# A change to a kernel

A Trainium2 kernel in Tile. Each change is traced through the code before it is run; then its result is given, and at the end why.

## The inputs

From the reference program:

~~~python
D_MODEL = 1024
BATCH = 1
SEQ = 512
DEPTH = 1
GRID_W = 64
CTX_LEN = 256
D_MIX = D_MODEL
RET_HEADS = 4
RET_WIDTH = D_MIX // 2
RET_DK = RET_WIDTH // RET_HEADS
RET_DV = RET_WIDTH // RET_HEADS
GLA_HEADS = 4
GLA_WIDTH = D_MIX - RET_WIDTH
GLA_DV = GLA_WIDTH // GLA_HEADS
GLA_DK = GLA_DV // 2
GLA_RANK = 16
GLA_GATE_NORM = 16.0
CHUNK = 64
ROPE_BASE = 10000.0
N_KEYS = 128
N_EXPERTS = N_KEYS * N_KEYS
PEER_HEADS = 8
PEER_TOPK = 16
PEER_DQ = 256
PEER_BLOCK = 128
N_MOD = 6
EPS = 1e-6
IN_SIZES = (RET_WIDTH, RET_WIDTH, RET_WIDTH, RET_WIDTH,
            GLA_HEADS * GLA_DK, GLA_HEADS * GLA_DK, GLA_WIDTH, GLA_WIDTH,
            GLA_RANK, GLA_RANK)
IN_COLS = sum(IN_SIZES)
kernel_name = "hymba_retention_gla_peer_dit"
F32 = jnp.float32
_drawn_inputs = setup_inputs
def setup_inputs(seed: int = 0) -> dict:
    key = jax.random.key(seed)
    ks = jax.random.split(key, 24)
    def nrm(k, shape, s):
        return jax.random.normal(k, shape, F32) * s
    base_logit = jnp.asarray(np.log(2.0 ** (5 + np.arange(RET_HEADS)) - 1.0), F32)[None, :]
    return {
        "x": nrm(ks[0], (BATCH, SEQ, D_MODEL), 1.0),
        "c": nrm(ks[1], (BATCH, D_MODEL), 1.0),
        "ctx": nrm(ks[2], (BATCH, CTX_LEN, D_MODEL), 1.0),
        "c_ctx": nrm(ks[3], (D_MODEL,), 1.0),
        "w_mod": nrm(ks[4], (DEPTH, D_MODEL, N_MOD * D_MODEL), 0.5 * D_MODEL ** -0.5),
        "b_mod": nrm(ks[5], (DEPTH, N_MOD * D_MODEL), 0.02),
        "norm1_w": 1.0 + nrm(ks[6], (DEPTH, D_MODEL), 0.02),
        "norm2_w": 1.0 + nrm(ks[7], (DEPTH, D_MODEL), 0.02),
        "w_in": nrm(ks[8], (DEPTH, D_MODEL, IN_COLS), D_MODEL ** -0.5),
        "ret_decay_f": base_logit + nrm(ks[9], (DEPTH, RET_HEADS), 0.05),
        "ret_decay_b": base_logit + nrm(ks[10], (DEPTH, RET_HEADS), 0.05),
        "gla_gk_up_f": nrm(ks[11], (DEPTH, GLA_RANK, GLA_HEADS * GLA_DK), GLA_RANK ** -0.5),
        "gla_gk_bias_f": nrm(ks[12], (DEPTH, GLA_HEADS * GLA_DK), 0.1),
        "gla_gk_up_b": nrm(ks[13], (DEPTH, GLA_RANK, GLA_HEADS * GLA_DK), GLA_RANK ** -0.5),
        "gla_gk_bias_b": nrm(ks[14], (DEPTH, GLA_HEADS * GLA_DK), 0.1),
        "w_out": nrm(ks[15], (DEPTH, D_MIX, D_MODEL), D_MIX ** -0.5),
        "peer_w_q": nrm(ks[16], (DEPTH, D_MODEL, PEER_HEADS * PEER_DQ), D_MODEL ** -0.5),
        "peer_k1": nrm(ks[17], (DEPTH, PEER_HEADS, N_KEYS, PEER_DQ // 2), (PEER_DQ // 2) ** -0.5),
        "peer_k2": nrm(ks[18], (DEPTH, PEER_HEADS, N_KEYS, PEER_DQ // 2), (PEER_DQ // 2) ** -0.5),
        "peer_down": nrm(ks[19], (DEPTH, N_EXPERTS, D_MODEL), D_MODEL ** -0.5),
        "peer_up": nrm(ks[20], (DEPTH, N_EXPERTS, D_MODEL), 0.5),
        "norm_f_w": 1.0 + nrm(ks[21], (D_MODEL,), 0.02),
    }
def setup_inputs(seed=0):
    import zlib
    import numpy as np
    out = dict(_drawn_inputs(seed))
    spreads = {}
    factors = {'norm1_w': 5.008,
     'norm2_w': 4.359,
     'gla_gk_bias_f': 7.261,
     'gla_gk_up_b': 2.714,
     'gla_gk_bias_b': 7.12,
     'norm_f_w': 2.741}
    for name, (base, spread) in spreads.items():
        noise = np.random.default_rng([zlib.crc32(name.encode()), seed]).standard_normal(out[name].shape)
        drawn = base * np.exp(spread * noise) if base else spread * noise
        out[name] = __import__('jax').numpy.asarray(drawn.astype(out[name].dtype))
    for name, factor in factors.items():
        out[name] = (out[name] * factor).astype(out[name].dtype)
    return out
~~~

## The kernel

This version passes the check below. Parts that the changes do not touch are left out, as marked.

~~~python
from contextlib import ExitStack
import numpy as np
import concourse.bass as bass
import concourse.tile as tile
from concourse import mybir
from concourse.masks import make_identity
F32 = mybir.dt.float32
F32R = mybir.dt.float32r
F16 = mybir.dt.float16
I32 = mybir.dt.int32
U32 = mybir.dt.uint32
AF = mybir.ActivationFunctionType
ALU = mybir.AluOpType
AX = mybir.AxisListType
P = 128
D = 1024
KT = 8
L = 512
LC = 256
H = 8
NEG = -3.0e38
EPS = 1e-6
GS = 1024.0
NB = 128
ROWS = ((0, 1, 16, 0), (1, 1, 8, 16), (2, 2, 5, 24), (4, 4, 3, 34), (8, 8, 1, 46))
NCAND = 54
ROWS8 = ((0, 1, 8, 0, 0, 0), (1, 1, 4, 8, 16, 0), (2, 2, 2, 12, 24, 5), (4, 4, 1, 16, 34, 3))
NC8 = 20
TB = 16
PG = P
NT = L - PG
NS = H * 16
TG = 32
AHEAD = (3, 4, 4, 4, 4, 4, 4, 4, 4, 4, 4, 4, 4, 4, 4, 4)
NTURN, NLEFT = 8, 12
DOTS_H, DOTS_G = 8, 40
def body(nc, tc, a, out, dbg=None):
    V, S, G, T, Y = nc.vector, nc.scalar, nc.gpsimd, nc.tensor, nc.sync
    MUL, ADD, SUB = ALU.mult, ALU.add, ALU.subtract
    es = ExitStack()
    def pool(name, bufs=1, **kw):
        return tc.tile_pool(name=name, bufs=bufs, **kw)
    def open_pool(name, bufs=1, **kw):
        return es.enter_context(pool(name, bufs, **kw))
# ... lines 45 to 47 left out
    psum = front.enter_context(pool("psf", space=bass.MemoryType.PSUM))
    banks = {"px": 4, "pc": 2, "ps": 2}
    def ps(name, tag="ps"):
        return psum.tile([P, 512], F32, tag=tag, name=name, bufs=banks[tag])
    def show(name, ap):
        if dbg is not None and name in dbg:
            Y.dma_start(dbg[name], ap)
    def mm3(o, ah, al, bh, bl, start, stop):
        T.matmul(o, ah, bh, start=start, stop=False)
        T.matmul(o, ah, bl, start=False, stop=False)
        T.matmul(o, al, bh, start=False, stop=stop)
    def split(hi, lo, src):
        S.activation(hi, src, AF.Copy)
        V.tensor_tensor(lo, src, hi.bitcast(F32), SUB)
    ident = cst.tile([P, P], F32, name="ident")
    make_identity(nc, ident)
    ones = cst.tile([P, P], F32, name="ones")
    V.memset(ones, 1.0)
    onesd = cst.tile([P, 1], F32, name="onesd")
    V.memset(onesd, 1.0 / D)
    onesh = cst.tile([P, 1], F32, name="onesh")
    V.memset(onesh, 1.0 / P)
    epsc = cst.tile([P, 1], F32, name="epsc")
    V.memset(epsc, EPS)
    onec = cst.tile([P, 1], F32, name="onec")
    V.memset(onec, 1.0)
    bmod = cst.tile([P, 48], F32, name="bmod")
    norms = cst.tile([P, 3, KT], F32, name="norms")
    modx = cst.tile([P, 48], F32, name="modx")
    modc = cst.tile([P, 16], F32, name="modc")
    a1x = cst.tile([P, KT], F32, name="a1x")
    a1c = cst.tile([P, KT], F32, name="a1c")
    a2x = cst.tile([P, KT], F32, name="a2x")
    g2s = cst.tile([P, KT], F32, name="g2s")
    g2d = drp.tile([KT, P], F32, name="g2d")
    fe = front.enter_context(pool("fe"))
    wk = front.enter_context(pool("wk", 2))
    early = ExitStack()
    ea = early.enter_context(pool("ea"))
    eps = ExitStack()
    def tmp_tile(name, n=L):
        return wk.tile([P, n], F32, tag="t", name=name, bufs=4)
    ctxT = ea.tile([P, KT, LC], F32, name="ctxT")
    xs = fe.tile([P, KT, L], F32, tag="og", name="xs")
    sx = fe.tile([P, D], F32, name="sx")
    scol = ea.tile([P, KT, 32], F32, name="scol")
    G.memset(scol, 0.0)
    ccol = ea.tile([P, KT, 2], F32, name="ccol")
    Y.dma_start(ccol, a["c_col"])
    Y.dma_start(bmod, a["bmodT"])
    Y.dma_start(norms, a["norms"])
    S.activation(scol[:, :, 0:2], ccol, AF.Silu)
    for k in range(0, KT, 2):
        Y.dma_start(xs[:, k:k + 2], a["xT"][:, k:k + 2])
    Y.dma_start(ctxT, a["ctxT"])
    wmas = []
    def wma_load():
        wmas.append(ea.tile([P, KT, 256], F32, name="wma", bufs=5))
        Y.dma_start(wmas[-1], a["wmoda"][len(wmas) - 1])
    wr0 = []
    def win0_load():
        wr0.append(wk.tile([P, 2, 512], F32, tag="wr", name="wr", bufs=3))
        Y.dma_start(wr0[-1], a["win"][0, len(wr0) - 1])
    wlr = wk.tile([P, KT, P], F32, tag="wr", name="wlr", bufs=3)
    wma_load()
    Y.dma_start(wlr, a["wlr"])
    win0_load()
    for i in range(3):
        wma_load()
    win0_load()
    def mod_later(j):
        wm = wk.tile([P, D], F32, tag="wr", name="wm", bufs=3)
        Y.dma_start(wm, a["wmodT"][j])
        V.scalar_tensor_tensor(wm, wm, 1.0, sx, MUL, MUL, accum_out=modx[:, j:j + 1])
    later = list(range(16, 48))
    def mods_step(n):
        for _ in range(n):
            if later:
                mod_later(later.pop(0))
    hxh = fe.tile([P, KT, L], F32R, name="hxh")
    hxl = fe.tile([P, KT, L], F32R, name="hxl")
    hch = fe.tile([P, KT, LC], F32R, tag="hch", name="hch")
    hcl = fe.tile([P, KT, LC], F32R, tag="hcl", name="hcl")
    def sumsq(acc, src, sq, first):
        if first:
            S.activation(acc, src, AF.Square)
        else:
            S.activation(sq, src, AF.Square)
            V.tensor_add(acc, acc, sq)
    def meansq(pt, terms):
        nc_ = terms[0].shape[-1] // P
        for i, sq in enumerate(terms):
            for c in range(nc_):
                T.matmul(pt[:, c:c + 1], sq[:, c * P:(c + 1) * P], onesd, start=(i == 0 and c == 0),
                         stop=(i == len(terms) - 1 and c == nc_ - 1))
    def sqrt_ahead(after):
        S.activation(cst.tile([P, 1], F32, tag="ahead", name="ahead"), after, AF.Sqrt, scale=0.0, bias=epsc)
    def inverse_rms(r, pt):
        S.activation(r, pt[:, :r.shape[-1]], AF.Sqrt, bias=epsc)
        V.reciprocal(r, r)
    def spread(pb, r, dg):
        nc_ = r.shape[-1]
        V.tensor_tensor(dg.rearrange("p (c j) -> p c j", j=P), ident[:, None, :].to_broadcast([P, nc_, P]),
                        r[:, :, None].to_broadcast([P, nc_, P]), MUL)
        T.matmul(pb[:, :nc_ * P], ones, dg, start=True, stop=True)
    def rstd(dst, pt, pb, dg, name):
        n = dst.shape[-1]
        r = cst.tile([P, n // P], F32, name=name)
        inverse_rms(r, pt)
        spread(pb, r, dg)
        S.activation(dst, pb[:, :n], AF.Copy)
        return dst
    sqrt_ahead(scol[:, 0, 0:1])
    sel = ea.tile([P, 2], F32, name="sel")
    V.tensor_reduce(sel, ident.rearrange("p (j c) -> p c j", j=4)[:, 0:2], AX.X, ADD)
    pmx = ps("pmx", "pc")
    def mod_first(k):
        for i in range(KT):
            j = 32 * (i % 4)
            T.matmul(pmx[j:j + 32, :256], scol[:, i], wmas[k][:, i], start=(i < 4), stop=(i >= 4))
        rma = ea.tile([P, 256], F32, name="rma", bufs=2)
        S.activation(rma, pmx[:, :256], AF.Copy)
        for c in range(2):
            T.matmul(pmx[:, 256 + 2 * c:258 + 2 * c], rma[:, c * P:(c + 1) * P], sel, start=True, stop=True)
        pm = pmx[:, 256:260].rearrange("p (s r) -> p s r", r=2)
        for r, m, o in ((1, modc, a1c), (0, modx, a1x)):
            V.tensor_tensor(m[:, k:k + 9:8], pm[:, :, r], bmod[:, k:k + 9:8], ADD)
            V.scalar_tensor_tensor(o[:, k:k + 1], m[:, 8 + k:9 + k], 1.0, norms[:, 0, k:k + 1], ADD, MUL)
    rsd = {}
    def rms_first(name, src, n):
        s2 = src.rearrange("p (a b) t -> p a (b t)", b=L // n)
        acc = ea.tile([P, L], F32, name="acc" + name)
        for k in range(KT * n // L):
            sumsq(acc, s2[:, k], k and tmp_tile("sq"), k == 0)
        pt = ps("ms")
        meansq(pt, [acc[:, i:i + n] for i in range(0, L, n)])
        rsd[name] = rstd(ea.tile([P, n], F32, name="rs" + name), pt, ps("rb", "px"), tmp_tile("dg", n), "r1" + name)
    rms_first("x", xs, L)
    mod_first(0)
    rms_first("c", ctxT, LC)
    def wpiece(src):
        wr = wk.tile([P, 2, 512], F32, tag="wr", name="wr", bufs=3)
        Y.dma_start(wr, src)
        return halves(wr)
    def halves(wr):
        wh = wk.tile([P, 2, 512], F32R, name="wh")
        wl = wk.tile([P, 2, 512], F32R, name="wl")
        split(wh, wl, wr)
        return wh, wl
    def group_start(ctx_cols):
        return [ps(f"px{i}", "px") for i in range(4)], [ps(f"pc{i}", "pc") for i in range(2)] if ctx_cols else None
    def group_piece(g, kp, px, pc, transposed, ctx_cols):
        wh, wl = wpiece(a["win"][g, kp])
        for kk in range(2):
            k = 2 * kp + kk
            st, sp = k == 0, k == KT - 1
            for i in range(4):
                s = slice(i * P, (i + 1) * P)
                if transposed:
                    mm3(px[i], wh[:, kk, s], wl[:, kk, s], hxh[:, k], hxl[:, k], st, sp)
                else:
                    mm3(px[i], hxh[:, k, s], hxl[:, k, s], wh[:, kk], wl[:, kk], st, sp)
            if ctx_cols:
                cs = slice(*ctx_cols)
                n = ctx_cols[1] - ctx_cols[0]
                for i in range(2):
                    s = slice(i * P, (i + 1) * P)
                    mm3(pc[i][:, :n], hch[:, k, s], hcl[:, k, s], wh[:, kk, cs], wl[:, kk, cs], st, sp)
    def group(g, transposed, ctx_cols=None):
        px, pc = group_start(ctx_cols)
        for kp in range(4):
            group_piece(g, kp, px, pc, transposed, ctx_cols)
            mods_step(2)
        return px, pc
    wlh = ea.tile([P, KT, P], F32R, name="wlh")
    wll = ea.tile([P, KT, P], F32R, name="wll")
    split(wlh, wll, wlr)
    plx, plc = ps("plx"), ps("plc")
    px = [ps(f"px{i}", "px") for i in range(4)]
    pc2 = ps("pc", "pc")
    pc = [pc2[:, :256], pc2[:, 256:]]
    whl = halves(wr0[0])
    for k in range(KT):
        kk = k % 2
        wh, wl = whl
        for src, n, a1, md, rs, hh, hl in ((ctxT, LC, a1c, modc, rsd["c"], hch, hcl), (xs, L, a1x, modx, rsd["x"], hxh, hxl)):
            tmp = tmp_tile("tmp")
            V.scalar_tensor_tensor(tmp[:, :n], src[:, k], a1[:, k:k + 1], rs[:, :n], MUL, MUL)
            S.activation(hh[:, k], tmp[:, :n], AF.Identity, bias=md[:, k:k + 1])
            V.scalar_tensor_tensor(hl[:, k], tmp[:, :n], md[:, k:k + 1], hh[:, k].bitcast(F32), ADD, SUB)
        if k + 4 < KT:
            wma_load()
        if k % 2 and k + 3 < KT:
            win0_load()
        if k + 1 < KT:
            mod_first(k + 1)
        mm3(plc[:, :LC], wlh[:, k], wll[:, k], hch[:, k], hcl[:, k], k == 0, k == KT - 1)
        mm3(plx, wlh[:, k], wll[:, k], hxh[:, k], hxl[:, k], k == 0, k == KT - 1)
        for i in range(4):
            s = slice(i * P, (i + 1) * P)
            mm3(px[i], wh[:, kk, s], wl[:, kk, s], hxh[:, k], hxl[:, k], k == 0, k == KT - 1)
        if k % 2 and k + 1 < KT:
            whl = halves(wr0[(k + 1) // 2])
        for i in range(2):
            s = slice(i * P, (i + 1) * P)
            mm3(pc[i], hch[:, k, s], hcl[:, k, s], wh[:, kk, 256:], wl[:, kk, 256:], k == 0 and i == 0, k == KT - 1 and i == 1)
    Y.dma_start(sx, a["c_row"].partition_broadcast(P))
    S.activation(sx, sx, AF.Silu)
    early.close()
    mixs = ExitStack()
    mx = mixs.enter_context(pool("mx"))
    lrT = mx.tile([64, L + LC], F32, tag="lr", name="lrT")
    V.memset(lrT, 1.0)
    gkx = mx.tile([64, 512], F32, tag="rope", name="gkx")
    Y.dma_start(gkx, a["gkx"])
    for r in (0, 32):
        S.activation(lrT[r:r + 16, L:], plc[r:r + 16, :LC], AF.Copy)
        S.activation(lrT[r:r + 16, :L], plx[r:r + 16], AF.Copy)
    gqk = mx.tile([P, 4, L], F32, tag="gqk", name="gqk")
    gqT, gkT = gqk[:, 0:2], gqk[:, 2:4]
    for i in range(2):
        S.activation(gqT[:, i], px[i], AF.Copy, scale=0.125)
        S.activation(gkT[:, i], px[2 + i], AF.Copy)
    kcu = mx.tile([P, 2, 256], F32, tag="qt", name="kcu")
    for i in range(2):
        S.activation(kcu[:, i], pc[i][:, :256], AF.Copy)
    lax = mx.tile([P, 4, 512], F32, tag="lax", name="lax")
    lac = mx.tile([P, 2, 512], F32, tag="lac", name="lac")
    gex = mx.tile([P, 4, 512], F32, tag="Sg", name="gex")
    gec = mx.tile([P, 2, 512], F32, tag="kt", name="gec")
    for i in (4, 5, 0, 1, 2, 3):
        ts = slice(i * P, (i + 1) * P)
        la, ge = (lax[:, i], gex[:, i]) if i < 4 else (lac[:, i - 4], gec[:, i - 4])
        pz = ps("pz")
        T.matmul(pz, lrT[:, ts], gkx, start=True, stop=True)
        V.tensor_single_scalar(la, pz, 0.0, ALU.min)
        V.scalar_tensor_tensor(ge, la, 2.0, pz, MUL, SUB)
        S.activation(ge, ge, AF.Exp)
    S.activation(gec, gec, AF.Ln, bias=onec)
    S.activation(gex, gex, AF.Ln, bias=onec)
    V.tensor_tensor(lac, lac, gec, SUB)
    for i in range(4):
        V.tensor_tensor(lax[:, i], lax[:, i], gex[:, i], SUB)
    tri = mx.tile([P, 5, P], F32, name="tri")
    Y.dma_start(tri, a["tri"])
    wctx = mx.tile([P, 2, 512], F32, tag="wctx", name="wctx")
    for i in range(2):
        pw = ps("pw")
        T.matmul(pw[:, :256], tri[:, 2], lac[:, i, :256], start=True, stop=(i == 1))
        if i == 0:
# ... lines 298 to 302 left out
    kcg = mx.tile([P, 2, 512], F32, tag="kc", name="kcg")
# ... lines 304 to 306 left out
    lg = mx.tile([P, 8], F32, name="lg")
    dec = mx.tile([P, 8], F32, name="dec")
    Y.dma_start(dec, a["decay"].partition_broadcast(P))
    ab = mx.tile([P, 8], F32, name="ab")
    u1 = mx.tile([P, 8], F32, name="u1")
    ln = mx.tile([P, 8], F32, name="ln")
    mz = mx.tile([P, 8], F32, name="mz")
    S.activation(ab, dec, AF.Abs)
    S.activation(ab, ab, AF.Exp, scale=-1.0)
# ... lines 316 to 318 left out
    V.tensor_single_scalar(mz, u1, 0.0, ALU.is_equal)
    V.tensor_tensor(u1, u1, mz, ADD)
    V.reciprocal(u1, u1)
    V.tensor_mul(ln, ln, u1)
    V.tensor_tensor(ln, ln, mz, ADD)
    V.tensor_mul(ln, ln, ab)
    V.scalar_tensor_tensor(lg, dec, 0.0, ln, ALU.min, SUB)
    pidx = mx.tile([P, 4], F32, name="pidx")
    Y.dma_start(pidx, a["pidx"])
    wret = mx.tile([P, 2, 2, 4], F32, name="wret")
# ... lines 329 to 333 left out
    gv = mx.tile([P, 4, 512], F32, tag="gv", name="gv")
    px, pc = group(1, False, (0, 512))
    for i in range(4):
        S.activation(gv[:, i], px[i], AF.Copy)
    vc = mx.tile([P, 2, 512], F32, tag="lac", name="vc")
    for i in range(2):
        S.activation(vc[:, i], pc[i], AF.Copy)
    S0 = mx.tile([P, 2, 2, P], F32, name="S0")
    for pr in range(2):
        vs = slice(pr * 256, (pr + 1) * 256)
        for d in range(2):
            fs = slice(d * 256 + pr * P, d * 256 + (pr + 1) * P)
            pst = ps("pst")
            for i in range(2):
                T.matmul(pst[:, :256], kcg[:, i, fs], vc[:, i, vs], start=(i == 0), stop=(i == 1))
            for e in range(2):
                es_ = slice(e * 64, (e + 1) * 64)
                S.activation(S0[es_, pr, d], pst[es_, e * P:(e + 1) * P], AF.Copy)
    og = fe.tile([P, 8, L], F32, tag="og", name="og")
    def head_norms(heads):
        pt = ps("pn")
        for i, h in enumerate(heads):
            sq = tmp_tile("sq")
            S.activation(sq, og[:, h], AF.Square)
            for c in range(4):
                T.matmul(pt[:, 4 * i + c:4 * i + c + 1], sq[:, c * P:(c + 1) * P], onesh, start=True, stop=True)
        r = cst.tile([P, 4 * len(heads)], F32, name=f"rh{heads[0]}")
        inverse_rms(r, pt)
        for i, h in enumerate(heads):
            pb = ps("pb")
            spread(pb, r[:, 4 * i:4 * i + 4], tmp_tile("dg"))
            V.tensor_mul(og[:, h], og[:, h], pb)
    for pr in range(2):
        Sg = mx.tile([P, 2, 8, P], F32, tag="Sg", name="Sg")
        qt = mx.tile([P, 2, L], F32, tag="qt", name="qt")
        kt = mx.tile([P, 2, L], F32, tag="kt", name="kt")
        EL = mx.tile([P, 2, 8], F32, name="EL")
        vs = slice(pr * 256, (pr + 1) * 256)
        def state(d, c):
            return S0[:, pr, d] if c == 7 * d else Sg[:, d, c]
        for d in range(2):
            fs = slice(d * 256 + pr * P, d * 256 + (pr + 1) * P)
            pg = ps("pg")
            for i in range(4):
                T.matmul(pg[:, i * P:(i + 1) * P], lax[:, i, fs], tri[:, d], start=True, stop=True)
            gs = tmp_tile("gs")
            S.activation(gs, pg, AF.Copy)
            ex = tmp_tile("ex")
            S.activation(ex, gs, AF.Exp)
            V.tensor_mul(qt[:, d], gqT[:, pr], ex)
            en = tmp_tile("en")
            S.activation(en, gs, AF.Exp, scale=-1.0)
            V.tensor_mul(kt[:, d], gkT[:, pr], en)
            g3 = gs.rearrange("p (c i) -> p c i", c=8)
            last = g3[:, :, 63:64] if d == 0 else g3[:, :, 0:1]
            S.activation(EL[:, d], last.rearrange("p c o -> p (c o)"), AF.Exp)
            df = tmp_tile("df")
            V.tensor_tensor(df.rearrange("p (c i) -> p c i", c=8), last.to_broadcast([P, 8, 64]), g3, SUB)
            S.activation(df, df, AF.Exp)
            V.tensor_mul(df, df, gkT[:, pr])
            ptr = ps("ptr")
            for i in range(4):
                T.transpose(ptr[:, i * P:(i + 1) * P], df[:, i * P:(i + 1) * P], ident)
            kn = wk.tile([P, 4, P], F32, name="kn")
            S.activation(kn, ptr.rearrange("p (i f) -> p i f", i=4), AF.Copy)
            us = wk.tile([P, 8, P], F32, tag="m4", name="us")
            for b in range(2):
                pus = [ps("pu") for e in range(2)]
                for x in range(2):
                    for e in range(2):
                        es_ = slice(e * 64, (e + 1) * 64)
                        T.matmul(pus[e][:, x * 256:(x + 1) * 256], kn[es_, 2 * b + x], gv[es_, 2 * b + x, vs], start=True, stop=True)
                us4 = us[:, 4 * b:4 * b + 4].rearrange("p (x e) f -> p x e f", x=2)
                for e in range(2):
                    pu4 = pus[e].rearrange("p (x e f) -> p x e f", x=2, e=2)
                    for h in range(2):
                        hs = slice(h * 64, (h + 1) * 64)
                        S.activation(us4[hs, :, e], pu4[hs, :, h], AF.Copy)
            for c in (range(7) if d == 0 else range(7, 0, -1)):
                n = c + 1 if d == 0 else c - 1
                V.scalar_tensor_tensor(Sg[:, d, n], state(d, c), EL[:, d, c:c + 1], us[:, c], MUL, ADD)
        both = [(e, 2 * pr + e, slice(e * 64, (e + 1) * 64)) for e in range(2)]
        pm = [[], []]
        for d in range(2):
            pscs = [ps("psc") for _ in both]
            for b in range(4):
                bs = slice(b * P, (b + 1) * P)
                for e, h, hs in both:
                    T.matmul(pscs[e][:, bs], kt[hs, d, bs], qt[hs, d, bs], start=True, stop=True)
            for e, h, hs in both:
                t1 = tmp_tile("pm").rearrange("p (b i) -> p b i", b=4)
                V.scalar_tensor_tensor(t1, pscs[e].rearrange("p (b i) -> p b i", b=4), 16.0,
                                       tri[:, d:d + 1].to_broadcast([P, 4, P]), MUL, MUL)
                pm[e].append(t1)
        pos = []
        for e, h, hs in both:
            V.tensor_tensor(pm[e][0], pm[e][0], pm[e][1], ADD)
            pos.append(ps("po"))
            for b in range(4):
                T.matmul(pos[e][:, b * P:(b + 1) * P], gv[:, b, h * P:(h + 1) * P], pm[e][0][:, b], start=(b == 0), stop=False)
        for c in range(8):
            for d in range(2):
                for e, h, hs in both:
                    T.matmul(pos[e][:, c * 64:(c + 1) * 64], state(d, c)[hs], qt[hs, d, c * 64:(c + 1) * 64],
                             start=False, stop=(c == 7 and d == 1))
        for e, h, hs in both:
            S.activation(og[:, 4 + h], pos[e], AF.Copy)
        head_norms((4 + 2 * pr, 5 + 2 * pr))
    rkT = mx.tile([P, 4, L], F32, name="rkT")
    rv = mx.tile([P, 4, 512], F32, name="rv")
    rope = mx.tile([P, 2, L], F32, tag="rope", name="rope")
    Y.dma_start(rope, a["rope"])
    def roped(dst, src):
        for i in range(4):
            sw = wk.tile([P, L], F32, name="sw")
            V.tensor_mul(sw[0:64], src[i][64:128], rope[64:128, 1])
            V.tensor_mul(sw[64:128], src[i][0:64], rope[0:64, 1])
            V.tensor_mul(dst[:, i], src[i], rope[:, 0])
            G.tensor_tensor(dst[:, i], dst[:, i], sw, ADD)
    px, pc = group(2, True, (0, 512))
    roped(rkT, px)
    kcr = mx.tile([P, 2, 2, 512], F32, tag="kc", name="kcr")
    for i in range(2):
        for d in range(2):
            V.tensor_tensor(kcr[:, d, i].rearrange("p (h f) -> p h f", h=4), pc[i].rearrange("p (h f) -> p h f", h=4),
                            wret[:, d, i][:, :, None].to_broadcast([P, 4, P]), MUL)
    px, pc = group(3, False, (0, 512))
    for i in range(4):
        S.activation(rv[:, i], px[i], AF.Copy)
    vcr = mx.tile([P, 2, 512], F32, tag="lac", name="vcr")
    for i in range(2):
        S.activation(vcr[:, i], pc[i], AF.Copy)
    Sr = mx.tile([P, 2, 4, P], F32, tag="wctx", name="Sr")
    for d in range(2):
        pst = ps("pst")
        for h in range(4):
            for i in range(2):
                T.matmul(pst[:, h * P:(h + 1) * P], kcr[:, d, i, h * P:(h + 1) * P], vcr[:, i, h * P:(h + 1) * P],
                         start=(i == 0), stop=(i == 1))
        S.activation(Sr[:, d], pst.rearrange("p (h f) -> p h f", h=4), AF.Copy)
    px, pc = group(4, True)
    rqT = fe.tile([P, 4, L], F32, tag="hch", name="rqT")
    roped(rqT, px)
    rel = mx.tile([P, 896], F32, tag="lr", name="rel")
    nlg = mx.tile([P, 4], F32, name="nlg")
    V.tensor_scalar_mul(nlg, lg[:, 4:8], -1.0)
    Y.dma_start(rel, a["rel"])
    toes = [fe.tile([P, 2, 896], F32, tag="hcl", name="toea"), mx.tile([P, 2, 896], F32, tag="lax", name="toeb")]
    for h in range(4):
        toe = toes[h // 2][:, h % 2]
        V.tensor_scalar(toe, rel, 0.0, lg[:, h:h + 1], ALU.max, MUL)
        tb = wk.tile([P, 896], F32, tag="m4", name="tb")
        V.tensor_scalar(tb, rel, 0.0, nlg[:, h:h + 1], ALU.min, MUL)
        V.tensor_tensor(toe, toe, tb, ADD)
        S.activation(toe, toe, AF.Exp)
        V.scalar_tensor_tensor(toe[:, 384:512], ident, 1.0, toe[:, 384:512], ADD, MUL)
    tpos = mx.tile([P, 2, L], F32, tag="kc", name="tpos")
    Y.dma_start(tpos, a["tpos"].partition_broadcast(P))
    for h in range(4):
        qd = []
        for d in range(2):
            w = tmp_tile("qdec")
            S.activation(w, tpos[:, d], AF.Exp, scale=lg[:, 4 * d + h:4 * d + h + 1])
            V.tensor_mul(w, w, rqT[:, h])
            qd.append(w)
        po = ps("po")
        for d in range(2):
            T.matmul(po, Sr[:, d, h], qd[d], start=(d == 0), stop=False)
        for b in range(4):
            psc = ps("psc", "pc")
            T.matmul(psc, rkT[:, h, b * P:(b + 1) * P], rqT[:, h], start=True, stop=True)
            pt = tmp_tile("pt")
            V.scalar_tensor_tensor(pt, psc, P ** -0.5, toes[h // 2][:, h % 2, 384 - P * b:896 - P * b], MUL, MUL)
            T.matmul(po, rv[:, b, h * P:(h + 1) * P], pt, start=False, stop=(b == 3))
        S.activation(og[:, h], po, AF.Copy)
    gates = []
    for g, tag in ((5, "gqk"), (6, "gv")):
        gt = mx.tile([P, 4, L], F32, tag=tag, name="gate")
        px, _ = group(g, True)
        for i in range(4):
            S.activation(gt[:, i], px[i], AF.Silu)
        gates.append(gt)
        if g == 5:
            head_norms((0, 1, 2, 3))
    mods_step(32)
    V.tensor_add(modx[:, 16:], modx[:, 16:], bmod[:, 16:])
    V.scalar_tensor_tensor(a2x, modx[:, 32:40], 1.0, norms[:, 1], ADD, MUL)
    V.tensor_scalar_mul(g2s, modx[:, 40:48], 1.0 / GS)
    Y.dma_start(g2d.rearrange("k p -> p k"), g2s)
    y = {}
    for g, th, tl in ((0, "hch", "hcl"), (1, "hxh", "hxl")):
        yh = fe.tile([P, 4, L], F32R, tag=th, name="yh")
        yl = fe.tile([P, 4, L], F32R, tag=tl, name="yl")
# ... lines 527 to 536 left out
    x2d = drp.tile([L // P, P, D], F32, name="x2d")
    xT = x2p.tile([P, KT, L], F32, name="xT")
    Y.dma_start(xT, a["xT"])
    rs2 = x2p.tile([P, L], F32, name="rs2")
    sqs = []
    for dh in range(2):
        px = [ps(f"px{i}", "px" if dh else "pc" if i < 2 else "ps") for i in range(4)]
        for mps in ((2,), (3,), (0, 1)):
            ws = [(2 * mp + kk, kk, *w) for mp in mps for w in [wpiece(a["wout"][dh, mp])] for kk in range(2)]
            for i, (k, kk, wh, wl) in [(i, w) for i in range(4) for w in ws] if len(mps) > 1 else [(i, w) for w in ws for i in range(4)]:
                s = slice(i * P, (i + 1) * P)
                mm3(px[i], wh[:, kk, s], wl[:, kk, s], *y[k], k == 4, k == 3)
        for i in range(4):
            k = 4 * dh + i
            V.scalar_tensor_tensor(xT[:, k], px[i], modx[:, 16 + k:17 + k], xT[:, k], MUL, ADD)
            if k == KT - 1:
                sqs.append(tmp_tile("sq"))
                S.activation(sqs[-1], xT[:, k], AF.Square)
                continue
            if k % 4 == 0:
                sqs.append(wk.tile([P, L], F32, tag="sw", name="acc2"))
            sumsq(sqs[-1], xT[:, k], k % 4 and tmp_tile("sq"), k % 4 == 0)
    show("x2", xT)
    pt2 = ps("ms2")
    meansq(pt2, sqs)
    rstd(rs2, pt2, ps("rb"), tmp_tile("dg"), "r2")
    front.close()
    psa = open_pool("psa", space=bass.MemoryType.PSUM)
# ... lines 565 to 570 left out
    hh = ff.tile([P, KT, L], F32R, name="hh")
    hl = ff.tile([P, KT, L], F32R, name="hl")
    act = open_pool("act", 4)
    ad = drp.tile([NB - NLEFT, P, NT], F32, name="ad")
    tk = ExitStack()
    tp = tk.enter_context(pool("tp"))
    eall = tp.tile([P, 4, H, 16], F32, name="eall")
    gall = tp.tile([P, 4, H, 16], F32, name="gall")
# ... lines 579 to 581 left out
    hg = tq.tile([P, KT, PG], F32, tag="hg", name="hg")
    for k in range(KT):
        tmp = tw.tile([P, L], F32, tag="qT", name="tmp")
        V.scalar_tensor_tensor(tmp, xT[:, k], a2x[:, k:k + 1], rs2, MUL, MUL)
        S.activation(hh[:, k], tmp, AF.Identity, bias=modx[:, 24 + k:25 + k])
        V.scalar_tensor_tensor(hl[:, k], tmp, modx[:, 24 + k:25 + k], hh[:, k].bitcast(F32), ADD, SUB)
        S.activation(hg[:, k], tmp[:, NT:], AF.Identity, bias=modx[:, 24 + k:25 + k])
    hr = ga.tile([P, D], F32, name="hr")
    for i in range(2):
        pt = ps("phr", "b")
        for k in range(4):
            T.transpose(pt[:, k * P:(k + 1) * P], hg[:, 4 * i + k], ident)
        S.activation(hr[:, 512 * i:512 * i + 512], pt, AF.Copy)
    def product(acc, src, p, tag, n):
        r = p.tile([P, KT, P], F32, tag=tag + "r", name=tag + "r", bufs=2 + (tag == "d"))
        Y.dma_start(r, src)
        rh = p.tile([P, KT, P], F32R, tag=tag + "h", name=tag + "h", bufs=2)
        rl = p.tile([P, KT, P], F32R, tag=tag + "l", name=tag + "l", bufs=2 + (tag == "d"))
        S.activation(rh, r, AF.Copy)
        V.tensor_tensor(rl, r, rh.bitcast(F32), SUB)
        for k in range(KT):
            mm3(acc, rh[:, k], rl[:, k], hh[:, k, :n], hl[:, k, :n], k == 0, k == KT - 1)
            if k % 2:
                yield
    def act_steps(i, at=None):
        pa = psa.tile([P, 512], F32, name="pa", bufs=2)[:, :NT]
        yield from product(pa, a["downT"][i], fw, "d", NT)
        if at is not None:
            S.activation(at, pa, AF.Gelu)
            return
        at = act.tile([P, NT], F32, name="at")
        S.activation(at, pa, AF.Gelu)
        S.dma_start(ad[i], at)
    def act_block(i):
        for _ in act_steps(i):
            pass
    nxt = 0
    def ahead(n):
        nonlocal nxt
        for _ in range(min(n, NB - NLEFT - nxt)):
            act_block(nxt)
            nxt += 1
    rows_e = ga.tile([P, NS], U32, name="rows_e")
    ag = ga.tile([P, NS], F32, name="ag")
    wg = ga.tile([P, NS], F32, name="wg")
    og_ = ga.tile([P, D], F32, name="og_")
    def row(table, s):
        r = ga.tile([P, D], F32, tag="row", name="row", bufs=6)
        G.indirect_dma_start(r, None, table, bass.IndirectOffsetOnAxis(rows_e[:, s:s + 1], 0))
        return r
    def row_steps():
        for s_ in range(NS):
            r = row(a["down"], s_)
            tc.keep_in_program_order(V.scalar_tensor_tensor(r, r, 1.0, hr, MUL, MUL, accum_out=ag[:, s_:s_ + 1]))
            yield
        S.activation(ag, ag, AF.Gelu)
        V.tensor_mul(wg, ag, wg)
        for s_ in range(NS):
            r = row(a["up"].rearrange("n p d -> (n p) d"), s_)
            w1 = wg[:, s_:s_ + 1]
            if s_:
                tc.keep_in_program_order(V.scalar_tensor_tensor(og_, r, w1, og_, MUL, ADD))
            else:
                V.tensor_scalar_mul(og_, r, w1)
            yield
    rowwise = row_steps()
    def rows_step(n):
        for _ in range(n):
            next(rowwise, None)
    keys = tq.tile([P, 16, P], F32, name="keys")
    Y.dma_start(keys, a["keysT"])
    ic = tq.tile([P, NCAND + NC8], F16, name="ic")
# ... lines 654 to 658 left out
    def query(blk):
        pq = ps("pq", "b")
        for _ in product(pq, a["wq"][blk], tq, "q", L):
            pass
        qTs[blk] = tw.tile([P, L], F32, name="qT")
        S.activation(qTs[blk], pq, AF.Copy)
    ex = tq.tile([P, 4, H, 16], F32, name="ex")
    query(0)
    for h in range(H):
        vv = tw.tile([P, 2, 4, 16], F32, name="vv")
        vi = tw.tile([P, 2, 4, 16], U32, name="vi")
        for half in range(2):
# ... lines 671 to 673 left out
            qT = qTs[blk]
            psc = ps("pks", "b")
            for t in range(4):
                T.matmul(psc[:, t * P:(t + 1) * P], qT[:, t * P:(t + 1) * P], keys[:, blk], start=True, stop=True)
            sc_ = tw.tile([P, 4, P], F32, name="sc_")
            S.activation(sc_, psc.rearrange("p (t n) -> p t n", t=4), AF.Copy)
            for t in range(4):
# ... lines 681 to 684 left out
                s2 = tw.tile([P, P], F32, name="s2")
# ... lines 686 to 690 left out
        fi = tw.tile([P, 2, 4, 16], F32, name="fi")
        G.tensor_scalar_mul(fi[:, 0], vi[:, 0], 128.0)
        G.tensor_copy(fi[:, 1], vi[:, 1])
        cs = tw.tile([P, 4, NCAND], F32, name="cs")
        ce = tw.tile([P, 4, NCAND + NC8], F32, name="ce")
        for src, dst, rows in ((vv, cs, ROWS), (fi, ce, ROWS + tuple((r[0], r[1], r[2], NCAND + r[3]) for r in ROWS8))):
            for a0, na, nb, off in rows:
                o = dst[:, :, off:off + na * nb].rearrange("p t (x y) -> p t x y", x=na)
                G.tensor_tensor(o, src[:, 0, :, a0:a0 + na][:, :, :, None].to_broadcast([P, 4, na, nb]),
                                src[:, 1, :, 0:nb][:, :, None, :].to_broadcast([P, 4, na, nb]), ADD)
        tv = gall[:, :, h]
        ti = tw.tile([P, 4, 16], U32, name="ti")
        for t in range(4):
            s3 = tw.tile([P, NCAND], F32, name="s3")
# ... lines 705 to 708 left out
            V.max_index(ti[:, t, 8:16], tv[:, t, 8:16], s3)
        G.tensor_tensor(ex[:, :, h], tv, tv[:, :, 0:1].to_broadcast([P, 4, 16]), SUB)
        if h == H - 1:
            S.activation(ex, ex, AF.Exp)
        tf = tw.tile([P, 2, 32, 2], F16, name="tf")
# ... lines 714 to 716 left out
        for half, (c0, nc_) in enumerate(((NCAND, NC8), (0, NCAND))):
            ks = slice(8 * half, 8 * half + 8)
            eq = tw.tile([P, 32 * NCAND], F16, name="eq")[:, :32 * nc_]
            V.tensor_tensor(eq.rearrange("p (k c q) -> p k c q", k=32, q=2),
                            ic[:, c0:c0 + nc_].rearrange("p (c q) -> p c q", q=2)[:, None].to_broadcast([P, 32, nc_ // 2, 2]),
                            tf[:, half, :, None, :].to_broadcast([P, 32, nc_ // 2, 2]), ALU.is_equal)
            pe = tw.tile([P, 32 * NCAND], F32, name="pe")[:, :32 * nc_]
            V.tensor_tensor(pe.rearrange("p (t k c) -> p t k c", t=4, k=8), eq.rearrange("p (t k c) -> p t k c", t=4, k=8),
                            ce[:, :, c0:c0 + nc_][:, :, None, :].to_broadcast([P, 4, 8, nc_]), MUL)
            V.tensor_reduce(eall[:, :, h, ks], pe.rearrange("p (t k c) -> p t k c", t=4, k=8), AX.X, ADD)
        V.tensor_copy(rows_e[:, 16 * h:16 * h + 16], eall[:, 3, h])
        pt = ps("px2", "b")
        for k in range(4):
            T.transpose(pt[:, k * P:(k + 1) * P], xT[:, 4 * (h % 2) + k, (h // 2) * P:(h // 2) * P + P], ident)
        xr = tw.tile([P, 512], F32, name="xr")
        S.activation(xr, pt, AF.Copy)
        Y.dma_start(x2d[h // 2, :, 512 * (h % 2):512 * (h % 2) + 512], xr)
    zs = tq.tile([P, 4, H], F32, name="zs")
    V.tensor_reduce(zs, ex, AX.X, ADD)
    V.reciprocal(zs, zs)
    V.tensor_tensor(gall, ex, zs[:, :, :, None].to_broadcast([P, 4, H, 16]), MUL)
    V.tensor_scalar_mul(wg, gall[:, 3].rearrange("p h k -> p (h k)"), GS)
    show("eall", eall)
# ... lines 740 to 744 left out
    gd = drp.tile([NT // TG, P, P, TG], F32, name="gd")
    eT = gw.tile([P, NT], F32, tag="o2", name="eT")
    gT = gw.tile([P, NT], F32, tag="on", name="gT")
    ahead(NTURN)
    for src, dst in ((eall, eT), (gall, gT)):
        pt = ps("ptr", "b")[:, :NT]
        for t in range(NT // P):
            T.transpose(pt[:, t * P:(t + 1) * P], src[:, t].rearrange("p h k -> p (h k)"), ident)
        V.tensor_copy(dst, pt)
    ei = gw.tile([P, NT], I32, tag="ow", name="ei")
    V.tensor_copy(ei, eT)
    ej = gw.tile([P, 2, NT], I32, tag="stg", name="ej")
    V.tensor_single_scalar(ej[:, 0], ei, 7, ALU.arith_shift_right)
    V.tensor_single_scalar(ej[:, 1], ei, 127, ALU.bitwise_and)
    ih = gp.tile([P, 2, NT], F16, name="ih")
    V.tensor_copy(ih, ej)
    gh = gp.tile([P, 2, NT], F16, name="gh")
    V.tensor_scalar_mul(gh[:, 0], gT, GS)
    V.scalar_tensor_tensor(gh[:, 1], gT, GS, gh[:, 0], MUL, SUB)
    io = gp.tile([P, P], F16, name="io")
    G.iota(io, [[1, P]], base=0, channel_multiplier=0, allow_small_or_imprecise_dtypes=True)
    i2 = gp.tile([P, 2, NT, 2], F16, name="i2")
    V.tensor_copy(i2, ih[:, :, :, None].to_broadcast([P, 2, NT, 2]))
    g2 = gp.tile([P, 2, NT, 2], F16, name="g2")
    V.tensor_copy(g2, gh[:, :, :, None].to_broadcast([P, 2, NT, 2]))
    def rows(ap):
        return ap.rearrange("p t (n q) -> p t n q", q=2)
    def wide(ap):
        return ap[:, :, None].to_broadcast([P, TB, P // 2, 2])
    def gate_products(stg, tb, o2, ow):
        for g in range(0, TB, 8):
            pg = psum.tile([P, 8, P], F32, tag="g", name="pgd", bufs=2)
# ... lines 777 to 786 left out
    def one_hots(tb):
        ts = slice(tb * TB, tb * TB + TB)
        o2 = gw.tile([P, TB, P], F16, name="o2")
        on = gw.tile([P, TB, P], F16, name="on")
        ow = gw.tile([P, 2, TB, P], F16, name="ow")
# ... lines 792 to 800 left out
    def acts():
        nonlocal nxt
        while nxt < NB - NLEFT:
            nxt += 1
            yield from act_steps(nxt - 1)
# ... lines 806 to 810 left out
    for tb in range(NT // TB):
        if tb % (TG // TB) == 0:
            stg = gw.tile([P, P, TG], F32, name="stg")
# ... lines 814 to 828 left out
    g2r = st.tile([P, D], F32, name="g2r", bufs=1)
    nfr = st.tile([P, D], F32, name="nfr", bufs=1)
    order = [*range(NB - NLEFT, NB), *range(NB - NLEFT)]
    def pair_steps(j):
        nonlocal gt
        i = order[2 * j]
        if j % 2 == 0:
            gt = st.tile([P, NT // TG, 4, TG], F32, name="gt", bufs=3)
            Y.dma_start(gt, gd[:, :, i:i + 4, :].rearrange("g p n t -> p g n t"))
        at = st.tile([P, 2, NT], F32, name="ae", bufs=4)
# ... lines 839 to 841 left out
        for x in range(2):
            if x and j >= NLEFT // 2:
                ur, uh, ul = [fw.tile([P, KT, P], t, tag="d" + n, name="d" + n, bufs=b).rearrange("p k e -> p (k e)")
                              for n, t, b in (("r", F32, 3), ("h", F32R, 2), ("l", F32R, 3))]
            else:
                ur, uh, ul = [st.tile([P, D], t, name="u" + n, bufs=3) for n, t in (("r", F32), ("h", F32R), ("l", F32R))]
# ... lines 848 to 856 left out
        wh = st.tile([P, 2, NT], F32R, name="wwh")
        wl = st.tile([P, 2, NT], F32R, name="wwl")
# ... lines 859 to 862 left out
    po = [psum.tile([P, D], F32, tag="po", name="po2", bufs=NT // P) for _ in range(NT // P)]
# ... lines 864 to 867 left out
    ss = cst.tile([P, 4, 3], F32, name="ss")
    def finish(tt, src, halves):
        xo = st.tile([P, D], F32, name="xo", bufs=4)
        Y.dma_start(xo, x2d[tt])
        yo = st.tile([P, D], F32, tag="ur", name="yo", bufs=3)
# ... lines 873 to 881 left out
        S.activation(s1, s1, AF.Sqrt, scale=1.0 / D, bias=epsc)
# ... lines 883 to 893 left out
        us, wh, wl = ready.pop(j)
# ... lines 895 to 919 left out
    same = (i[:, None] // 64) == (i[None, :] // 64)
# ... lines 921 to 945 left out
    def tr(m):
        return m.reshape(KT, P, -1).transpose(1, 0, 2)
# ... lines 948 to 975 left out
def kernel(**inputs):
# ... lines 977 to 980 left out
    args = {
        k: nc.dram_tensor(f"in_{k}", v.shape, mybir.dt.from_np(v.dtype), kind="ExternalInput").ap()
        for k, v in arrays.items()
    }
    out = nc.dram_tensor("out_0", (L // P, P, D), F32, kind="ExternalOutput").ap()
# ... lines 986 to 991 left out
~~~

## The check

Each version is built for the chip and then run in the instruction-level simulator with its race detector on. The run must end, and the outputs must be finite and agree with the reference within bounds. A version can fail by a data race, a semaphore race, a deadlock, NaN or inf, wrong values, a read of memory that it has not written, or a refusal by the build. The simulator fills memory that was never written with NaN and refuses most reads of bytes that still belong to an earlier tile. Tile gives a tile its slot at its first write; tiles of one tag take their slots in the order in which the code first writes them, while other ready work may be reordered; a deadlock over slots is found when the kernel is built.

## Change 1, to the kernel above

~~~diff
--- before.py
+++ after.py
@@ -99,7 +99,6 @@
     S.activation(scol[:, :, 0:2], ccol, AF.Silu)
     for k in range(0, KT, 2):
         Y.dma_start(xs[:, k:k + 2], a["xT"][:, k:k + 2])
-    Y.dma_start(ctxT, a["ctxT"])
     wmas = []
     def wma_load():
         wmas.append(ea.tile([P, KT, 256], F32, name="wma", bufs=5))
@@ -112,6 +111,7 @@
     wma_load()
     Y.dma_start(wlr, a["wlr"])
     win0_load()
+    Y.dma_start(ctxT, a["ctxT"])
     for i in range(3):
         wma_load()
     win0_load()
@@ -184,7 +184,6 @@
         rsd[name] = rstd(ea.tile([P, n], F32, name="rs" + name), pt, ps("rb", "px"), tmp_tile("dg", n), "r1" + name)
     rms_first("x", xs, L)
     mod_first(0)
-    rms_first("c", ctxT, LC)
     def wpiece(src):
         wr = wk.tile([P, 2, 512], F32, tag="wr", name="wr", bufs=3)
         Y.dma_start(wr, src)
@@ -226,31 +225,38 @@
     px = [ps(f"px{i}", "px") for i in range(4)]
     pc2 = ps("pc", "pc")
     pc = [pc2[:, :256], pc2[:, 256:]]
-    whl = halves(wr0[0])
-    for k in range(KT):
-        kk = k % 2
-        wh, wl = whl
-        for src, n, a1, md, rs, hh, hl in ((ctxT, LC, a1c, modc, rsd["c"], hch, hcl), (xs, L, a1x, modx, rsd["x"], hxh, hxl)):
-            tmp = tmp_tile("tmp")
-            V.scalar_tensor_tensor(tmp[:, :n], src[:, k], a1[:, k:k + 1], rs[:, :n], MUL, MUL)
-            S.activation(hh[:, k], tmp[:, :n], AF.Identity, bias=md[:, k:k + 1])
-            V.scalar_tensor_tensor(hl[:, k], tmp[:, :n], md[:, k:k + 1], hh[:, k].bitcast(F32), ADD, SUB)
-        if k + 4 < KT:
-            wma_load()
-        if k % 2 and k + 3 < KT:
-            win0_load()
-        if k + 1 < KT:
-            mod_first(k + 1)
+    def hidden(k, src, n, a1, md, rs, hh, hl):
+        tmp = tmp_tile("tmp")
+        V.scalar_tensor_tensor(tmp[:, :n], src[:, k], a1[:, k:k + 1], rs[:, :n], MUL, MUL)
+        S.activation(hh[:, k], tmp[:, :n], AF.Identity, bias=md[:, k:k + 1])
+        V.scalar_tensor_tensor(hl[:, k], tmp[:, :n], md[:, k:k + 1], hh[:, k].bitcast(F32), ADD, SUB)
+    whs = [halves(wr0[0])]
+    for k in range(KT + 1):
+        if k < KT:
+            wh, wl = whs[k // 2]
+            hidden(k, xs, L, a1x, modx, rsd["x"], hxh, hxl)
+            if k + 4 < KT:
+                wma_load()
+            if k % 2 and k + 3 < KT:
+                win0_load()
+            mm3(plx, wlh[:, k], wll[:, k], hxh[:, k], hxl[:, k], k == 0, k == KT - 1)
+            for i in range(4):
+                s = slice(i * P, (i + 1) * P)
+                mm3(px[i], wh[:, k % 2, s], wl[:, k % 2, s], hxh[:, k], hxl[:, k], k == 0, k == KT - 1)
+            if k + 1 < KT:
+                mod_first(k + 1)
+        if k == 0:
+            rms_first("c", ctxT, LC)
+            continue
+        k -= 1
+        wh, wl = whs[k // 2]
+        hidden(k, ctxT, LC, a1c, modc, rsd["c"], hch, hcl)
         mm3(plc[:, :LC], wlh[:, k], wll[:, k], hch[:, k], hcl[:, k], k == 0, k == KT - 1)
-        mm3(plx, wlh[:, k], wll[:, k], hxh[:, k], hxl[:, k], k == 0, k == KT - 1)
-        for i in range(4):
-            s = slice(i * P, (i + 1) * P)
-            mm3(px[i], wh[:, kk, s], wl[:, kk, s], hxh[:, k], hxl[:, k], k == 0, k == KT - 1)
-        if k % 2 and k + 1 < KT:
-            whl = halves(wr0[(k + 1) // 2])
         for i in range(2):
             s = slice(i * P, (i + 1) * P)
-            mm3(pc[i], hch[:, k, s], hcl[:, k, s], wh[:, kk, 256:], wl[:, kk, 256:], k == 0 and i == 0, k == KT - 1 and i == 1)
+            mm3(pc[i], hch[:, k, s], hcl[:, k, s], wh[:, k % 2, 256:], wl[:, k % 2, 256:], k == 0 and i == 0, k == KT - 1 and i == 1)
+        if k % 2 == 0 and k + 2 < KT:
+            whs.append(halves(wr0[k // 2 + 1]))
     Y.dma_start(sx, a["c_row"].partition_broadcast(P))
     S.activation(sx, sx, AF.Silu)
     early.close()
~~~

### Trace

1. Hunk by hunk.
 - Hunks 1 and 2 move `Y.dma_start(ctxT, a["ctxT"])` behind the first `wma_load()`, the `wlr` load and the first `win0_load()`. Buffer: `ctxT` in `ea`, queue `Y`.
 - Hunk 3 removes the early `rms_first("c", ctxT, LC)`. Touched: PSUM tags "ps" (`ms`) and "px" (`rb`), SBUF tag "t", `accc`, `rsc`, `r1c`.
 - Hunk 4 splits the loop body. `hidden` does one source; the image side runs at trip k, the context side at trip k for k-1; `mod_first(k + 1)` moves behind the image matmuls; `rms_first("c", ...)` now runs inside trip 0; `whl` becomes the list `whs`, appended on the context side. Touched: `plx`, `plc`, `px[0..3]`, `pc2`, `pmx`, tags "wh", "wl", "wr", "wma", "t".

2. The `ctxT` load. Its first reader is now `sumsq` inside `rms_first("c")` in trip 0, later in code than the DMA. The writer is the same DMA under the same name, and Tile makes the reader wait for it. Closed.

3. The list of weight halves. Does `whs[k // 2]` always exist? Before the loop it has length 1. Trip 0 uses index 0 and continues. Trip 1: image k=1 uses index 0; context k=0 satisfies `k % 2 == 0 and k + 2 < KT` and appends `halves(wr0[1])`. Trip 2: image uses index 1, context k=1 uses 0. Trip 3: image index 1, context k=2 appends `wr0[2]`. Trip 4: image index 2. Trip 5: context k=4 appends `wr0[3]`. Trip 6: image index 3. Trip 7: context k=6 has 8 < 8 false. Trip 8: context k=7 uses index 3. The indices hold.

4. The raw weight loads. `wr` has 3 slots: `wlr`, `wr0[0]`, `wr0[1]`. `win0_load()` at image k=1 brings `wr0[2]` into the slot of `wlr`, released after `split(wlh, wll, wlr)`; k=3 brings `wr0[3]` into that of `wr0[0]`, released after `halves(wr0[0])`, which precedes the loop. `wr0[2]` is read in trip 3, after its load in trip 1. Closed by `if k % 2 and k + 3 < KT`.

5. The `wma` slots. Four loads stand before the loop; trip 0 makes the fifth, trip 1 the sixth, reusing the slot of `wmas[0]`, whose reader `mod_first(0)` comes earlier. Trip 3 makes the eighth, reusing that of `wmas[2]`, read in trip 1. `mod_first(7)` in trip 6 has its data. `a1x[:, k]` and `modx[:, k]` for trip k come from `mod_first(k)` in trip k-1, and the context reads the columns one trip later still. No fault here.

6. PSUM tag "ps", 2 banks. First writes in order: `ms` of "x"; then `plx` in trip 0 (`mm3(plx, ...)`); then `ms` of "c"; then `plc` in trip 1. `ms` x is finished after `inverse_rms`, so `ms` c takes that bank while `plx` holds the other; `plc` takes it after `inverse_rms` of c. This tag can be served, provided `rsd["c"]` is not otherwise blocked. Although `plx, plc = ps("plx"), ps("plc")` stands before, slots go at first write, so the earlier call does no harm.

7. PSUM tag "pc", 2 banks: `pmx` takes one in `mod_first(0)`, `pc2` the other at context k=0. `pmx` lives through `mod_first(7)`. Two tiles, two banks. Closed by `banks = {"px": 4, "pc": 2, "ps": 2}`.

8. PSUM tag "px", 4 banks. The question is whether `ps("rb", "px")` of the context norm finds a bank. First writes in code order: `rb` of "x" (freed after `S.activation(dst, pb[:, :n], AF.Copy)`); then in trip 0 `for i in range(4): ... mm3(px[i], ...)` first-writes `px0`, `px1`, `px2`, `px3`, one bank each, all four taken; then, still in trip 0, `rms_first("c", ctxT, LC)` reaches `spread(pb, r, dg)`, whose `T.matmul(pb[:, :nc_ * P], ones, dg, ...)` first-writes `rb` c. That is a fifth tile on four banks, and it must wait for one of `px0..px3` to be released.

9. When is a `px[i]` released? Its last writes are the matmuls with `k == KT - 1` in trip 7, and its last reads are `S.activation(gqT[:, i], px[i], AF.Copy, scale=0.125)` and `S.activation(gkT[:, i], px[2 + i], AF.Copy)` after `early.close()`. So `rb` c waits for the image side of trip 7.

10. Can the image side finish without the context norm? Image k=4 reads `whs[2]`. "wh" and "wl" sit in `wk`, opened with 2 buffers, so `halves(wr0[2])` needs the slot of `whs[0]`. The last readers of `whs[0]` are the context matmuls `mm3(pc[i], hch[:, k, s], ..., wh[:, k % 2, 256:], ...)` at context k=0 and 1. These read `hch[:, 0]` and `hch[:, 1]`, made by `hidden` with `rs = rsd["c"]`. `rsd["c"]` is the copy out of `rb` c. The chain closes: `rb` c waits for a "px" bank; the bank waits for image k=7; image k=4 waits for `whs[2]`; `whs[2]` waits for context k=0 and 1; those wait for `rb` c.

11. A second, earlier closure: tag "t", 4 slots. `hidden` at image k=1 takes a "t" tile, then context k=0 first-writes its own `tmp` by `V.scalar_tensor_tensor(tmp[:, :n], src[:, k], a1[:, k:k + 1], rs[:, :n], MUL, MUL)`, which reads `rsd["c"]`. First writes of a tag keep code order, so the `tmp` of image k=2 cannot be written before it. The image side thus stops after k=1, and k=7 is never reached.

12. Could the scheduler escape by writing `rb` c before `px3`? Tiles of one tag are first written in code order, and the four `px` writes stand before the call in trip 0, so no. Before the change `rms_first("c")` stood ahead of the loop, so its `rb` was written and copied out before `px0` took a bank; the removal takes away precisely that order.

13. Remaining places. `pc2` uses `start` only at `k == 0 and i == 0`, with k already decremented, so the Trainium skill's rule that a first matmul clears the written-bits of the whole bank is kept, and `i == 1` overwrites on clear bits. `hidden` operands are the former ones, in SBUF, and legal. `accc` and `rsc` stay in `ea`, closed only after the loop. No growth in SBUF beyond what stood there.

14. Weighing. The only fault found is the slot cycle over the "px" banks, present on every schedule that respects tag order, and met while the kernel is built, before any value could be computed. The forecast is a deadlock.

Verdict before the run: it deadlocks (chance of passing: 3 in 100).

### Result

The version deadlocked.

~~~text
DeadlockException: Deadlock detected!
Tile rb_256 (needed by I-262, InstMatmult from kernel.py::152) is waiting for a slot of tag 'px' of pool 'psf' (bufs=4); all of that tag's slots are held by px0_193, px1_194, px2_195, px3_196.
Tile wh_422 (needed by I-424, InstActivation from kernel.py::60) is waiting for a slot of tag 'wh' (without tag= or offset=, a tile's tag is its name) of pool 'wk' (bufs=2); all of that tag's slots are held by wh_198, wh_316.
Tile wm_777 (needed by I-778, InstDMACopy from kernel.py::120) is waiting for a slot of tag 'wr' of pool 'wk' (bufs=3); all of that tag's slots are held by wr_270, wr_376, wr_735.
If the tiles on a line above must be live at the same time, raise bufs= for their tag or give some of them another tag.
  line 992, in kernel: with tile.TileContext(nc) as tc:
~~~

## Trying a fix

Steps 8 to 10 found this fault: rb_256 is the context norm's `rb`, px0_193 to px3_196 hold the four "px" banks, and wh_422 is step 10's third pair, with wh_198 and wh_316 holding both slots. The norm needs a bank outside that tag.

~~~diff
--- before.py
+++ after.py
@@ -182,5 +182,5 @@
         pt = ps("ms")
         meansq(pt, [acc[:, i:i + n] for i in range(0, L, n)])
-        rsd[name] = rstd(ea.tile([P, n], F32, name="rs" + name), pt, ps("rb", "px"), tmp_tile("dg", n), "r1" + name)
+        rsd[name] = rstd(ea.tile([P, n], F32, name="rs" + name), pt, ps("rb"), tmp_tile("dg", n), "r1" + name)
     rms_first("x", xs, L)
     mod_first(0)
~~~

Tag "ps" is now first written as `ms` x, `rb` x, `plx`, `ms` c, `rb` c, `plc`. With `plx` in one bank, the other serves the last three in turn: the Sqrt frees `ms` c before `spread`, and the copy frees `rb` c before `plc`. Bank counts are unchanged. The third pair of halves then finds the first one's readers behind it. A second fault hidden by the build's stop is the remaining risk, a small one. Chance of passing: 91 in 100.

The patched version passed the check.

The run confirms that the printed orders of slots in "ps" and in the halves can be served; the patched version was not run on a chip. It cures the fault and keeps the whole change. No overlap is given up, as each new slot wait is for work that the waiting write already follows, by its data or by the order of first writes in its tag. "The norm needs a bank outside that tag" is too strong: calling `rms_first("c", ...)` ahead of the `px` matmuls in trip 0 also breaks the cycle, at the cost of part of the new order.

## Why change 1 failed

The deciding rule is given with the check: a tile gets its slot at its first write, and tiles of one tag are first written in code order. Before the change that same order protected these lines, because the context norm stood ahead of the loop, so its `rb` was copied out before any image accumulator took its bank.

On a chip. The build stops while the instructions are being ordered, so no program exists and nothing reaches a chip.

The trace in hindsight. The forecast was right. Step 8 decided it, and steps 9 and 10 supply the return path; the first two lines of the message that name a tile bear them out.

Step 11, the order of first writes in tag "t", follows the rule given with the check, but the message has no line for that tag. That closure also ran through `rsd["c"]`. In the patched version the context norm no longer waits for a "px" bank, so the closure has no cause there, and the passing run agrees.

The failing build does not by itself confirm all of the checks of steps 3 to 7 and 13. The patched version keeps the lines that they rest on, save that `rb` joins the tag counted in step 6, and it passed with them.

To carry over. When a helper that takes its own tile, in PSUM or SBUF, moves behind the first writes of long-lived tiles of the same tag, count the live tiles against the tag's slots. Then follow whether freeing one depends on that helper's result, through other tags too.
